# A change to a kernel

A Trainium2 kernel in raw Bass. Each change is traced through the code before it is run; then its result is given, and at the end why.

## The inputs

From the reference program:

~~~python
D_MODEL = 1024
BATCH = 1
SEQ = 512
DEPTH = 1
CTX_LEN = 256
GRID_W = 64
N_HEADS = 8
QK_NOPE = 64
QK_ROPE = 32
QK_DIM = QK_NOPE + QK_ROPE
V_DIM = 64
Q_LORA = 384
KV_LORA = 256
ATTN_WIDTH = N_HEADS * V_DIM
ROPE_THETA = 10000.0
ROPE_AXIS_PAIRS = QK_ROPE // 4
Q_BLOCK = 128
SSM_WIDTH = 512
SSM_GROUP = 16
SSM_GROUPS = SSM_WIDTH // SSM_GROUP
SSM_STATE = 64
FFN_HIDDEN = 2816
CONV_W = 3
N_BRANCH = 2
EPS = 1e-6
IN_SPLITS = (Q_LORA, Q_LORA + KV_LORA, Q_LORA + KV_LORA + QK_ROPE,
             Q_LORA + KV_LORA + QK_ROPE + SSM_WIDTH)
IN_WIDTH = Q_LORA + KV_LORA + QK_ROPE + SSM_WIDTH + N_BRANCH * D_MODEL
kernel_name = "hybrid_mla_s5_convffn_prefix_ctx"
~~~

The reference program's inputs, by name, type and shape:

~~~text
x: float32 [1, 512, 1024]
c: float32 [1, 1024]
ctx: float32 [1, 256, 1024]
c_ctx: float32 [1024]
w_mod: float32 [1, 1024, 6144]
b_mod: float32 [1, 6144]
norm1_g: float32 [1, 1024]
norm2_g: float32 [1, 1024]
w_in: float32 [1, 1024, 3232]
q_a_g: float32 [1, 384]
w_uq: float32 [1, 384, 768]
kv_a_g: float32 [1, 256]
w_ukv: float32 [1, 256, 1024]
q_norm_g: float32 [1, 96]
k_norm_g: float32 [1, 96]
w_o_attn: float32 [1, 512, 1024]
lam_re_f: float32 [1, 32, 64]
lam_im_f: float32 [1, 32, 64]
log_dt_f: float32 [1, 32]
c_re_f: float32 [1, 32, 16, 64]
c_im_f: float32 [1, 32, 16, 64]
lam_re_b: float32 [1, 32, 64]
lam_im_b: float32 [1, 32, 64]
log_dt_b: float32 [1, 32]
c_re_b: float32 [1, 32, 16, 64]
c_im_b: float32 [1, 32, 16, 64]
b_re: float32 [1, 32, 64, 16]
b_im: float32 [1, 32, 64, 16]
d_skip: float32 [1, 512]
w_glu: float32 [1, 512, 2048]
w_out: float32 [1, 1024, 1024]
w_up: float32 [1, 1024, 5632]
conv_w: float32 [1, 3, 5632]
conv_b: float32 [1, 5632]
w_down: float32 [1, 2816, 1024]
~~~

## The kernel

This version passes the check below. Parts that the changes do not touch are left out, as marked.

~~~python
from contextlib import ExitStack
import numpy as np
import concourse.bass as bass
from concourse import mybir
from concourse.alu_op_type import AluOpType as ALU
F32 = mybir.dt.float32
F32R = mybir.dt.float32r
I32 = mybir.dt.int32
ACT = mybir.ActivationFunctionType
AX = mybir.AxisListType
P = 128
D = 1024
KD = D // P
T = 512
C = 256
TT_N, CT_N = T // P, C // P
H, NOPE, ROPE, VD = 8, 64, 32, 64
QK = NOPE + ROPE
QL, KVL = 384, 256
SSM = 512
G, GC, NS = 32, 16, 64
NP = G // 2
L = 8
CK, CC = T // L, C // L
NK = CC + CK
NB, GB, PB = 4, 8, 4
FF = 2816
KF = FF // P
IN_W = QL + KVL + ROPE + SSM + 2 * D
U0 = QL + KVL + ROPE
GATE0 = U0 + SSM
PW = 2048
EPS = 1e-6
SCALE = QK ** -0.5
V_BMOD, V_N1, V_N2, V_DSKIP, V_QAG, V_KVAG = 0, 48, 56, 64, 68, 71
V_W0, V_W1, V_W2, V_CB = 73, 117, 161, 205
V_LAM, V_LDT, V_C, V_END = 249, 313, 345, 361
GATE_ORDER = ("gate", "mod2", "gate") * 4
EARLY_MOD2 = 8
STREAM = ["mod1"] * 2 + ["lat", "mod2", "lat", "mod2", "u"] + ["mod2"] * 3 + ["u"] + ["mod2"] * 2 + ["lat", "mod2"] + list(GATE_ORDER) + ["uq"] * 2 + ["ukv"] + ["glu"] * 4 \
    + ["wo"] * 2 + ["mod2"] * 4 + ["wout"] * 4 + ["up"] * 22 + ["down"] * 12
def positions():
    n_of, s_of, s_at, is_split = {}, {}, [], []
    s = 0
    for n, stage in enumerate(STREAM):
        n_of.setdefault(stage, []).append(n)
        split = not stage.startswith("mod")
        is_split.append(split)
        s_at.append(s)
        if split:
            s_of.setdefault(stage, []).append(s)
            s += 1
    return n_of, s_of, s_at, is_split
N_OF, S_OF, S_AT, IS_SPLIT = positions()
N_OF_SPLIT = [n for n in range(len(STREAM)) if IS_SPLIT[n]]
TILES = {"lat": 5, "u": 12, "lat2": 4, "gate": 16, "uq": 8, "ukv": 12, "glu": 16, "wo": 8, "wout": 8,
# ... lines 57 to 63 left out
    def __init__(self, eng, sem):
        self.eng, self.sem, self.base, self.local = eng, sem, 0, 0
    def __call__(self, ins):
        ins.then_inc(self.sem, 1)
        self.local += 1
    def wait(self):
        self.eng.wait_ge(self.sem, self.base + self.local)
    def step(self, ins):
        self(ins)
        self.wait()
    def enter(self, i, per_round):
        self.outer = self.base + self.local
        self.per_round = per_round
        self.base, self.local = self.outer + i * per_round, 0
    def leave(self, rounds):
        assert self.local == self.per_round, (self.local, self.per_round)
        self.base, self.local = self.outer + rounds * self.per_round, 0
def rope_tables():
    pos = np.arange(T)
    freqs = (10000.0 ** (-np.arange(ROPE // 4, dtype=np.float32) / (ROPE // 4))).astype(np.float32)
    row = (pos // 64).astype(np.float32)[:, None] * freqs
    col = (pos % 64).astype(np.float32)[:, None] * freqs
    ang = np.concatenate([row, col], axis=-1).astype(np.float64)
    return np.concatenate([np.cos(ang), np.sin(ang)], axis=-1).astype(np.float32)
def build(nc, a, out):
    ctx = ExitStack()
    with ctx:
        def sem(name):
            return ctx.enter_context(nc.semaphore(name))
        ORIGIN = 16512
        def at(name, kb, shape, dt=F32):
            return nc.alloc_sbuf_tensor_at(name, shape, dt, offset=ORIGIN + int(kb * 1024))
        raw = [at(f"raw{i}", 8 * i, [P, PW]) for i in range(2)]
# ... lines 97 to 101 left out
        def small(name, shape, dt=F32):
            t = at(name, o[0], shape, dt)
            n = 1
            for d in shape[1:]:
                n *= d
            o[0] += ((n * 4 + 31) // 32 * 32) / 1024
            assert o[0] <= 70.01, (name, o[0])
            return t
        ident = small("ident", [P, P])
        ones = small("ones", [P, P])
        VEC = small("VEC", [P, V_END])
# ... lines 113 to 115 left out
        LP = small("LP", [P, 2, 9, 32])
# ... lines 117 to 133 left out
        CP_ = [at("CP0", 146, [P, 2, 2, PB, 9 * GC]), at("CP1", 54, [P, 2, 2, PB, 9 * GC])]
        BP = at("BP", 155, [P, 2, 2, PB, P])
        bbd = at("bbd", 163, [P, 2, 2, PB, 32])
        E_ = [at("E0", 165, [P, 2, 8, NK]), at("E1", 48, [P, 2, 8, NK])]
        CT = at("CT", 171, [P, 2, 2, NP, GC])
        BB = at("BB", 175, [P, 2, 2, NP, GC])
# ... lines 140 to 144 left out
        TMP = at("TMP", 146, [P, 44, 32])
# ... lines 146 to 155 left out
        SBD = [at("SBD0", 126, [P, 2, PB, 2, CK]), at("SBD1", 191, [P, 2, PB, 2, CK])]
        U = at("U", 179, [P, GB, NK])
        Ub = at("Ub", 182, [P, GB, NK])
        W = at("W", 185, [P, 2, 2, PB, NK])
        Ysb = at("Ysb", 185, [P, GB, CK])
        zp = at("zp", 200, [P, 7, 2, 32])
        pt1 = at("pt1", 195, [P, 512])
        ytok = at("ytok", 187, [64, L, P])
        tmpC = at("tmpC", 197, [P, PB * 9 * GC])
        tmpA = at("tmpA", 197, [P, PB, NK])
        tmpB = at("tmpB", 198.5, [P, PB, NK])
        Kf = at("Kf", 190, [P, 15 * GC])
        gst = [at(f"gst{i}", 202 + 2 * i, [P, T]) for i in range(2)]
        kr = at("kr", 206, [P, 6, ROPE])
        y_hi = at("y_hi", 70, [P, 4, T], F32R)
        y_lo = at("y_lo", 78, [P, 4, T], F32R)
        sT = at("sT", 86, [P, KD, T])
        qT = at("qT", 102, [QK, H, T])
        V = at("V", 118, [P, 6, H * VD])
        kT = at("kT", 130, [QK, H, C + T])
        cq_hi = at("cq_hi", 86, [P, 3, T], F32R)
        cq_lo = at("cq_lo", 92, [P, 3, T], F32R)
        ckv_hi = at("ckv_hi", 158, [P, 2, C + T], F32R)
        ckv_lo = at("ckv_lo", 164, [P, 2, C + T], F32R)
        gload = [at(f"gload{i}", 154 + 2 * i, [P, T]) for i in range(4)]
        sg = [at(f"sg{i}", 162 + 2 * i, [P, T]) for i in range(2)]
        qsb = at("qsb", 170, [P, TT_N, H, QK])
        ksb = at("ksb", 182, [P, 6, H, QK])
        sqt = [at(f"sqt{i}", 200 + 2 * i, [P, T]) for i in range(2)]
        tq = at("tq", 130, [P, 4, 512])
        qkg = at("qkg", 204, [P, 2, QK])
        rope = at("rope", 204.75, [P, TT_N, 32])
        stq = at("stq", 205.25, [P, 2, 80])
        stq3 = at("stq3", 206.75, [P, 6])
        Pm = [at(f"Pm{i}", 170 + 3 * i, [P, C + T]) for i in range(2)]
        PT = [at(f"PT{i}", 176 + 3 * i, [P, 6, P]) for i in range(2)]
# ... lines 192 to 210 left out
        ps = ctx.enter_context(nc.psum_tensor("ps", [P, 8, 512], F32))
        bank = [ps[:, i, :] for i in range(8)]
        u_dram = nc.dram_tensor("u_scratch", (C + T, SSM), F32, kind="Internal").ap()
        kf_dram = nc.dram_tensor("kf_scratch", (NB, P, 15 * GC), F32, kind="Internal").ap()
        xT_dram = nc.dram_tensor("xT_scratch", (P, KD, T), F32, kind="Internal").ap()
        gate_dram = nc.dram_tensor("gate_scratch", (16, P, T), F32, kind="Internal").ap()
        def rows(w):
            return w.rearrange("(k p) n -> p k n", p=P)
# ... lines 219 to 221 left out
        def width(stage, p):
            return {"lat": (2048, 2048, 1280)[p] if stage == "lat" else 0, "uq": 1152,
                    "down": (2048, 2048, 1536)[p % 3]}.get(stage, 2048)
# ... lines 225 to 249 left out
        def down_part(pair, kk, buf):
            n = (8, 8, 6)[kk]
            return buf[:, 0:n * 256].rearrange("p (k n) -> p k n", k=n), w_down_v[:, 8 * kk:8 * kk + n, bass.ds(pair * 256, 256)]
        def sems(names):
            return [sem(n) for n in names.split()]
# ... lines 255 to 269 left out
        v_mm, v_read, state_ready, y_mm, y_evac = sems("v_mm v_read state_ready y_mm y_evac")
# ... lines 271 to 273 left out
        q_sq, sq_used, v_copy, q_ready, k_ready, qk_T, qk_A, qk_D = sems("q_sq sq_used v_copy q_ready k_ready qk_T qk_A qk_D")
        sg_ready, sgs_ready, s_ready = sems("sg_ready sgs_ready s_ready")
        s_mm, max_ready, exp_ready, p_T, pt_A, pt_D, o_mm, o_evac = sems("s_mm max_ready exp_ready p_T pt_A pt_D o_mm o_evac")
# ... lines 277 to 281 left out
        def transfers(stage):
            return 2 if stage in ("glu", "up") else 1
        def raw_in_count(n):
            return 16 * sum(transfers(STREAM[m]) for m in range(n % 2, n + 1, 2))
# ... lines 286 to 296 left out
            tiles_through[N_OF["glu"][p_]] = TILE0["glu"] + 4 * p_ + 4
            tiles_through[N_OF["wout"][p_]] = TILE0["wout"] + 2 * p_ + 2
        for p_ in range(22):
            tiles_through[N_OF["up"][p_]] = TILE0["up"] + 2 * p_ + 2
        def wait_used(eng, n):
            if STREAM[n] == "mod1":
                return eng.wait_ge(mod1_pe, n + 1)
            if STREAM[n] == "mod2":
                return eng.wait_ge(mod2_used, N_OF["mod2"].index(n) + 1)
            if STREAM[n] == "down":
                p = n - N_OF["down"][0]
# ... lines 308 to 313 left out
        def split_hi(act, s):
            n = N_OF_SPLIT[s]
            w = width(STREAM[n], N_OF[STREAM[n]].index(n))
            act.wait_ge(raw_in[n % 2], raw_in_count(n))
            if s >= 2:
                wait_used(act, N_OF_SPLIT[s - 2])
            else:
                act.wait_ge(mod1_pe, 3 + s)
            act.activation(whi[s % 2][:, 0:w], raw[n % 2][:, 0:w], ACT.Copy).then_inc(hi_ready, 1)
        def split_lo(dve, s):
            n = N_OF_SPLIT[s]
            w = width(STREAM[n], N_OF[STREAM[n]].index(n))
            dve.wait_ge(hi_ready, s + 1)
            if s < 2:
                dve.wait_ge(mod1_pe, 5 + s)
            dve.tensor_tensor(wlo[s % 2][:, 0:w], raw[n % 2][:, 0:w], whi[s % 2][:, 0:w].bitcast(F32),
                              ALU.subtract).then_inc(lo_ready, 1)
        def qk_tile(i):
            if i < H:
                return qT[:, i, :], T
            h, part = (i - H) // 2, (i - H) % 2
            return (kT[:, h, T:], C) if part else (kT[:, h, 0:T], T)
        block = ctx.enter_context(nc.Block())
        @block.sync
        def _(sp):
            def load(n, p=None):
                stage = STREAM[n]
                p = N_OF[stage].index(n) if p is None else p
                if n >= 2:
                    if IS_SPLIT[n - 2]:
                        sp.wait_ge(lo_ready, S_AT[n - 2] + 1)
                    else:
                        wait_used(sp, n - 2)
                for dst, src in parts(stage, p, raw[n % 2]):
                    sp.dma_start(dst, src).then_inc(raw_in[n % 2], 16)
            def load_down(n, pair, kk):
                sp.wait_ge(lo_ready, S_AT[n - 2] + 1)
                dst, src = down_part(pair, kk, raw[n % 2])
                sp.dma_start(dst, src).then_inc(raw_in[n % 2], 16)
            def load_mod1(p, buf, signal):
                for dst, src in parts("mod1", p, buf):
                    sp.dma_start(dst, src).then_inc(signal, 16)
            sp.dma_start(VEC[:, :], a["vectors"]).then_inc(vec_ready, 16)
            load_mod1(0, raw[0], raw_in[0])
# ... lines 358 to 362 left out
            for n in range(N_OF["lat"][0], N_OF["uq"][0]):
                if n == N_OF["gate"][0]:
                    for i in range(4):
                        sp.wait_ge(u_out[i], 16 * 3)
                    for j in range(L):
                        sp.dma_start(ustage[0:NK, L - 1 - j, :],
                                     u_dram.rearrange("(k j) c -> j k c", j=L)[j]).then_inc(utok_in, 16)
                load(n)
                if n == N_OF["lat"][0]:
                    sp.dma_start(Bld[:, :, :, :], a["b"]).then_inc(b_in, 16)
                    sp.dma_start(CT[:, :, :, :, :], a["c_states"]).then_inc(c_in, 16)
                    sp.wait_ge(xT_ready, KD)
                    sp.dma_start(xT_dram, xT[:, :, :]).then_inc(xT_out, 16)
            for n in N_OF["uq"] + N_OF["ukv"]:
                load(n)
            sp.wait_ge(y_mm, NB)
            sp.wait_ge(state_ready, 2 * NB)
            sp.wait_ge(xT_out, 16)
            sp.dma_start(xT[:, :, :], xT_dram).then_inc(xT_back, 16)
            for n in range(N_OF["glu"][0], N_OF["up"][2]):
                load(n)
            n0 = N_OF["up"][0]
            with sp.Fori(1, 11) as i:
                for j in range(2):
                    sp.wait_ge(lo_ready, S_AT[n0] + 2 * i + j - 1)
                    for dst, src in parts("up", 2 * i + j, raw[(n0 + j) % 2]):
                        sp.dma_start(dst, src).then_inc(raw_in[(n0 + j) % 2], 16)
            n0 = N_OF["down"][0]
            for j in range(2):
                load_down(n0 + j, 0, j)
            sp.wait_ge(lo_ready, S_AT[n0] + 1)
            dst, src = down_part(0, 2, raw[(n0 + 2) % 2])
            sp.dma_start(dst, src).then_inc(raw_in[(n0 + 2) % 2], 16)
            for j in range(3):
                load_down(n0 + 3 + j, 1, j)
            with sp.Fori(1, 2) as i:
                for j in range(6):
                    sp.wait_ge(lo_ready, S_AT[n0] + 6 * i + j - 1)
                    dst, src = down_part(2 * i + j // 3, j % 3, raw[(n0 + j) % 2])
                    sp.dma_start(dst, src).then_inc(raw_in[(n0 + j) % 2], 16)
            for pair in range(4):
                sp.wait_ge(ost_ready, pair + 1)
# ... lines 405 to 409 left out
        def _(pool):
# ... lines 411 to 417 left out
            def tt(o_, x_, y_, op):
                return pool.tensor_tensor(o_, x_, y_, op)
            def ts(o_, x_, s1, s2=None, op0=ALU.mult, op1=ALU.add):
                if s2 is None:
                    return pool.tensor_scalar(o_, x_, s1, None, op0)
                return pool.tensor_scalar(o_, x_, s1, s2, op0, op1)
            def stt_(o_, x_, s, y_, op0, op1):
                ch.step(ts(TMP[:, 43, :], x_, s, None, op0))
                return tt(o_, TMP[:, 43, :], y_, op1)
            pool.wait_ge(vec_ready, 16)
            tmp = [TMP[:, k, :] for k in range(44)]
            def dm(v):
                return v.rearrange("p (d m) -> p d m", d=2)
            def exp(y, x, s):
                xc, n, f, q = s
                ch.step(ts(xc, x, -87.0, 88.0, ALU.max, ALU.min))
                ch.step(ts(n, xc, 1.4426950408889634, 12582912.0, ALU.mult, ALU.add))
                ch.step(ts(n, n, -12582912.0, None, ALU.add))
                ch.step(stt_(f, n, -0.693359375, xc, ALU.mult, ALU.add))
                ch.step(stt_(f, n, 2.12194440e-4, f, ALU.mult, ALU.add))
                ch.step(ts(q, f, 1.0 / 5040))
                for c_ in (1.0 / 720, 1.0 / 120, 1.0 / 24, 1.0 / 6, 0.5, 1.0):
                    ch.step(stt_(q, q, c_, f, ALU.add, ALU.mult))
                ch.step(ts(n.bitcast(I32), n, 8388608.0, 127.0 * 8388608.0))
                ch.step(stt_(y, q, 1.0, n, ALU.add, ALU.mult))
                ch.step(stt_(y, x, -87.0, y, ALU.is_ge, ALU.mult))
# ... lines 444 to 465 left out
            def cmul(o_, x_, y_, t, shape=None):
                b_ = (lambda v: v.to_broadcast(shape)) if shape else (lambda v: v)
                ch(tt(o_[0], x_[0], b_(y_[0]), ALU.mult))
                ch(tt(t[0], x_[1], b_(y_[1]), ALU.mult))
                ch(tt(o_[1], x_[1], b_(y_[0]), ALU.mult))
                ch(tt(t[1], x_[0], b_(y_[1]), ALU.mult))
                ch.wait()
                ch(tt(o_[0], o_[0], t[0], ALU.subtract))
                ch(tt(o_[1], o_[1], t[1], ALU.add))
                ch.wait()
# ... lines 476 to 526 left out
            def mul(o_, x_, y_, shape):
                ch(pool.tensor_tensor(o_, x_.to_broadcast(shape), y_.to_broadcast(shape), ALU.mult))
            def turn(d, part, pairs, forward):
                v = LP[:, part, 0:9, :].rearrange("p q (d m) -> p d m q", d=2)[:, d, pairs, :]
                return (v if forward else v[:, :, ::-1])
            for b in range(NB):
# ... lines 533 to 556 left out
                CP, E = CP_[b % 2], E_[b % 2]
# ... lines 558 to 624 left out
            def load_gate(t):
                pool.dma_start(gload[t % 4][:, :], gate_dram[8 + t if t < 8 else t - 8]).then_inc(gload_in[t % 4], 16)
# ... lines 627 to 640 left out
        def _(act):
# ... lines 642 to 645 left out
            def sum_squares(t, src):
                return act.activation(junk[:, :], src, ACT.Square, accum_out=stv[:, t:t + 1])
            def mod1_row(p):
                act.wait_ge(mod1_pe, p + 1)
                act.activation(mrow[:, 256 * p:256 * p + 256], bank[6 + p % 2][0:2, 0:256], ACT.Copy).then_inc(mrow_ready, 1)
# ... lines 651 to 681 left out
            def lat_tile(t, i, dst, width_, gain):
                act.wait_ge(tile_done, t + 1)
                if i >= 2:
                    act.wait_ge(stat_mm, i - 1)
                src = bank[6 + t % 2][:, 0:width_]
                act.activation(gst[i % 2][:, 0:width_], src, ACT.Square).then_inc(sq_lat, 1)
                act.activation(dst, src, ACT.Identity, scale=VEC[:, gain:gain + 1]).then_inc(tile_free, 1)
            lat_tiles = [(cq[:, 0, :], T, V_QAG), (cq[:, 1, :], T, V_QAG + 1), (cq[:, 2, :], T, V_QAG + 2),
                         (ckv[:, 0, C:], T, V_KVAG), (ckv[:, 0, 0:C], C, V_KVAG),
# ... lines 691 to 696 left out
            for t in range(12):
# ... lines 698 to 701 left out
                act.wait_ge(tile_done, t0 + t + 1)
                act.activation(ust[t % 4][:, :], bank[(t0 + t) % 2 + 6][:, 0:256], ACT.Copy).then_inc(tile_free, 1)
                act.wait_ge(tile_free, t0 + t + 1)
                act.dma_start(u_dram[P * (t % 6):P * (t % 6) + P, 256 * (t // 6):256 * (t // 6) + 256],
                              ust[t % 4][:, :]).then_inc(u_out[t % 4], 16)
            t0 = TILE0["lat2"]
            for i, (dst, width_) in enumerate(((krT[:, C:], T), (krT[:, 0:C], C))):
                act.wait_ge(tile_done, t0 + i + 1)
                act.activation(dst, bank[6 + (t0 + i) % 2][0:ROPE, 0:width_], ACT.Copy).then_inc(tile_free, 1)
            for i in range(2):
                lat_tile(t0 + 2 + i, 5 + i, *lat_tiles[5 + i])
                if i == 0:
                    split_hi(act, S_OF["gate"][0])
            def group_order(b):
                act.activation(utok[0:NK, b, :].rearrange("p (g j c) -> p g j c", g=GB, j=L),
                               ustage[0:NK, :, P * b:P * b + P].rearrange("p j (g c) -> p g j c", c=GC),
                               ACT.Copy).then_inc(ug_A, 1)
            act.wait_ge(kr_T, 1)
            act.activation(kr[:, :, :].rearrange("p t r -> p (t r)"), bank[5][:, 0:6 * ROPE], ACT.Copy).then_inc(kr_ready, 1)
            act.wait_ge(utok_in, 16 * L)
            group_order(1)
            group_order(3)
            def gate_tile(m, t):
                if m >= 2:
                    act.wait_ge(gate_out[m % 2], 16 * (m // 2))
                act.wait_ge(tile_done, t + 1)
                act.activation(gst[m % 2][:, :], bank[6 + t % 2][:, :], ACT.Sigmoid).then_inc(tile_free, 1)
                act.wait_ge(tile_free, t + 1)
                act.dma_start(gate_dram[m], gst[m % 2][:, :]).then_inc(gate_out[m % 2], 16)
            act.wait_ge(ug_A, 2)
            act.wait_ge(ug_D, 2)
            for b in range(NB):
                t = TILE0["gate"] + 4 * b
                for i in range(2):
                    act.wait_ge(u_T, 2 * b + 1 + i)
                    act.activation(U[:, 4 * i:4 * i + 4, :].rearrange("p g k -> p (g k)"), bank[i][:, 0:4 * NK], ACT.Copy).then_inc(u_evacA, 1)
                act.wait_ge(bp_T, b + 1)
                for d in range(2):
                    act.activation(WinT[:, 0, d].rearrange("p m n -> p (m n)"), bank[2 + d][:, :], ACT.Copy).then_inc(winT_A, 1)
                split_hi(act, S_OF["gate"][2 * b] + 1)
                act.wait_ge(bp_ready, 2 * b + 1)
                if b:
                    act.wait_ge(t_mm, b)
                for g2 in range(2):
                    half = slice(64 * g2, 64 * g2 + 64)
                    act.activation(bbd[half, :, :, :, GC * g2:GC * g2 + GC].rearrange("p r d m c -> p (r d) m c"),
                                   BB[half, :, :, PB * b:PB * b + PB, :].rearrange("p r d m c -> p (r d) m c"),
                                   ACT.Copy).then_inc(bbd_ready, 1)
                if b == 0:
                    act.wait_ge(stat_mm, 7)
# ... lines 752 to 762 left out
                if b == NB - 1:
                    act.wait_ge(cp_ready, NB + 1)
                    act.activation(cq_hi[:, :, :], cq[:, :, :], ACT.Copy).then_inc(prep_hi, 1)
                    act.wait_ge(state_ready, 2 * NB)
                    act.activation(ckv_hi[:, :, :], ckv[:, :, :], ACT.Copy).then_inc(prep_hi, 1)
                act.wait_ge(y_mm, b + 1)
                act.activation(Ysb[:, :, :].rearrange("p g k -> p (g k)"), bank[0][:, :], ACT.Copy).then_inc(y_evac, 1)
                act.wait_ge(y_T, b + 1)
                act.activation(ytok[:, :, 0:64].rearrange("p j (g c) -> p g j c", c=GC),
                               bank[1][0:64, :].rearrange("p (g j c) -> p g j c", g=4, j=L), ACT.Copy).then_inc(ytok_A, 1)
                act.wait_ge(y_T2, b + 1)
                act.activation(utok[:, b, 0:L * CK].rearrange("p (j k) -> p j k", j=L), bank[3][:, :].rearrange("p (j k) -> p j k", j=L),
# ... lines 775 to 777 left out
            for r, name in enumerate(("q_norm_g", "k_norm_g")):
                act.dma_start(qkg[:, r, :], a[name].rearrange("(o n) -> o n", o=1).to_broadcast([P, QK])).then_inc(attn_consts_in, 16)
            act.dma_start(rope[:, :, :], a["rope"].rearrange("(t p) n -> p t n", p=P)).then_inc(attn_consts_in, 16)
            t0 = TILE0["uq"]
            for t in range(8):
# ... lines 783 to 788 left out
                act.activation(qsb[:, t % 4, 4 * (t // 4):4 * (t // 4) + 4, :].rearrange("p h d -> p (h d)"),
                               bank[4 + t % 4][:, 0:384], ACT.Copy).then_inc(tile_free, 1)
            t0 = TILE0["ukv"]
            split_hi(act, S_OF["glu"][0])
            for t in range(12):
# ... lines 794 to 796 left out
                act.activation(sqt[t % 2][:, 0:256].rearrange("p (h e) -> p h e", h=4), nope, ACT.Square).then_inc(q_sq, 1)
                act.activation(ksb[:, t // 2, 4 * (t % 2):4 * (t % 2) + 4, 0:NOPE], nope, ACT.Copy).then_inc(tile_free, 1)
            s0 = S_OF["glu"][0]
            def split_hi_at(s_first, k, i, rounds, wait_sem, wait_value):
                s = s_first + k
                n = N_OF_SPLIT[s]
                act.wait_ge(raw_in[n % 2], raw_in_count(n) + 16 * transfers(STREAM[n]) * (rounds // 2) * i)
                act.wait_ge(wait_sem, wait_value)
                w = width(STREAM[n], N_OF[STREAM[n]].index(n))
                act.activation(whi[s % 2][:, 0:w], raw[n % 2][:, 0:w], ACT.Copy).then_inc(hi_ready, 1)
            t0 = TILE0["glu"]
            for p in range(4):
                split_hi(act, s0 + p + 1)
                for mi in range(2):
                    m = 2 * p + mi
                    act.wait_ge(tile_done, t0 + 2 * m + 2)
                    if m >= 2:
                        act.wait_ge(s_ready, m - 1)
                    act.activation(sg[m % 2][:, :], bank[4 + (2 * m + 1) % 4][:, :], ACT.Sigmoid).then_inc(sg_ready, 1)
            for i in range(0, 24, 2):
                act.wait_ge(qk_T, i + 1)
                dst, w = qk_tile(i)
                act.activation(dst, bank[i % 4][0:QK, 0:w], ACT.Copy).then_inc(qk_A, 1)
            split_hi(act, S_OF["wo"][1])
            def exp(i):
                act.wait_ge(max_ready, i + 1)
                if i >= 2:
                    act.wait_ge(p_T, 2 * (i - 2) + 2)
                act.activation(Pm[i % 2][:, :], ps[:, 2 * (i % 2):2 * (i % 2) + 2, 0:384], ACT.Exp, scale=SCALE,
                               bias=smx[:, i % 4, 1:2], accum_out=smx[:, i % 4, 2:3]).then_inc(exp_ready, 1)
            exp(0)
            for i in range(4 * H):
                act.wait_ge(p_T, 2 * i + 2)
                if i >= 2:
                    act.wait_ge(o_mm, i - 1)
                act.activation(PT[i % 2][:, 3:6, :].rearrange("p a b -> p (a b)"), bank[5][:, 0:384], ACT.Copy).then_inc(pt_A, 1)
                if i + 1 < 4 * H:
                    exp(i + 1)
            for k in range(4):
                act.wait_ge(o_T, k + 1)
                act.activation(oT_hi[:, k, :], bank[k][:, :], ACT.Copy).then_inc(oT_hi_r, 1)
            for m in range(KD):
                if m == 4:
                    split_hi(act, S_OF["wout"][0])
                act.wait_ge(mg_f, m + 1)
                act.activation(mg_hi[:, m, :], mgf[m % 2][:, :], ACT.Copy).then_inc(mg_h, 1)
            for p in range(4):
                split_hi(act, S_OF["wout"][p] + 1)
# ... lines 845 to 857 left out
            def up_round(i, j, more):
# ... lines 859 to 868 left out
                act.wait_ge(act_f, f + 1)
                act.activation(act_hi[:, bass.ds(f, 1), :], cv[0][j][:, None, :], ACT.Copy).then_inc(act_h, 1)
            up_round(0, 0, True)
            up_round(0, 1, True)
# ... lines 873 to 879 left out
            def rows_out(pair, par):
                for mi in range(2):
                    act.wait_ge(xo_T, 2 * pair + mi + 1)
                    act.activation(ost[par][:, :, P * mi:P * mi + P],
                                   bank[2 * par + mi][:, :].rearrange("p (t n) -> p t n", t=TT_N),
                                   ACT.Copy).then_inc(ost_ready if mi else act_chain, 1)
            for p in range(11):
                split_hi(act, s0 + 1 + p)
# ... lines 888 to 895 left out
        def _(dve):
            ch = Chain(dve, dve_chain)
            V_ = dve
            def tt(o_, x_, y_, op):
                return V_.tensor_tensor(o_, x_, y_, op)
            def ts(o_, x_, s1, s2=None, op0=ALU.mult, op1=ALU.add):
                if s2 is None:
                    return V_.tensor_scalar(o_, x_, s1, None, op0)
                return V_.tensor_scalar(o_, x_, s1, s2, op0, op1)
            def stt_(o_, x_, s, y_, op0, op1):
                return V_.scalar_tensor_tensor(out=o_, in0=x_, scalar=s, in1=y_, op0=op0, op1=op1)
            def rsqrt(y, v, t):
                ch.step(ts(y.bitcast(I32), v.bitcast(I32), -0.5, 1597463007.0))
                for _ in range(3):
                    ch.step(stt_(t, y, -0.5, y, ALU.mult, ALU.mult))
                    ch.step(tt(t, t, v, ALU.mult))
                    ch.step(stt_(y, t, 1.5, y, ALU.add, ALU.mult))
            V_.wait_ge(consts_ready, 1)
            ch.step(V_.tensor_reduce(dmask[:, :], ident[:, :].rearrange("p (g c) -> p c g", c=GC), AX.X, ALU.add))
            def mod_panel(w, acc, r):
                for k in range(KD):
                    if k == 0:
                        ch.step(ts(acc, w[:, k, :], cs[:, k, r:r + 1]))
                    elif k < KD - 1:
                        ch.step(stt_(acc, w[:, k, :], cs[:, k, r:r + 1], acc, ALU.mult, ALU.add))
                    else:
                        return stt_(acc, w[:, k, :], cs[:, k, r:r + 1], acc, ALU.mult, ALU.add)
# ... lines 923 to 956 left out
            def mod2_panel(q, acc):
                n = N_OF["mod2"][q]
                V_.wait_ge(raw_in[n % 2], raw_in_count(n))
                mod_panel(raw[n % 2][:, :].rearrange("p (k n) -> p k n", k=KD), acc, 0).then_inc(mod2_used, 1)
# ... lines 961 to 984 left out
            for b in range(NB):
# ... lines 986 to 1009 left out
                for d in range(2):
# ... lines 1011 to 1014 left out
                    E = E_[b % 2]
# ... lines 1016 to 1033 left out
                    for r, (x1_, y1_, op) in enumerate(((wr, wi, ALU.add), (wi, wr, ALU.subtract))):
# ... lines 1035 to 1037 left out
                        for g2 in range(2):
                            half = slice(64 * g2, 64 * g2 + 64)
                            ins = tt(SBD[r][half, d, :, g2, :], tmpA[half, :, 0:CK], tmpB[half, :, 0:CK], op)
                            if r == 1 and g2 == 1:
                                ins.then_inc(state_ready, 1)
                                V_.wait_ge(state_ready, 2 * b + 1 + d)
                            else:
                                ch(ins)
                        ch.wait()
                split_lo(dve, S_OF["gate"][2 * b] + 2)
                if b + 1 < NB:
# ... lines 1049 to 1051 left out
                    else:
                        V_.wait_ge(y_mm, b)
                    CPn, pr, sh = CP_[(b + 1) % 2], slice(PB * (b + 1), PB * (b + 2)), [P, PB, 9, GC]
                    cr, ci = (CT[:, 1, r, pr, :][:, :, None, :].to_broadcast(sh) for r in range(2))
# ... lines 1056 to 1068 left out
                if b == NB - 1:
                    for i, (full, hi, lo) in enumerate(((cq, cq_hi, cq_lo), (ckv, ckv_hi, ckv_lo))):
                        V_.wait_ge(prep_hi, i + 1)
                        tt(lo[:, :, :], full[:, :, :], hi[:, :, :].bitcast(F32), ALU.subtract).then_inc(prep_lo, 1)
                V_.wait_ge(y_T, b + 1)
                V_.tensor_copy(ytok[:, :, 64:128].rearrange("p j (g c) -> p g j c", c=GC),
# ... lines 1075 to 1107 left out
            def qk_norm_part(m):
                if m == 0:
                    V_.wait_ge(sq_used, 20)
                    V_.wait_ge(kr_ready, 1)
                    V_.wait_ge(tile_free, TILE0["glu"])
                    ch.step(tt(sqt[0][:, 0:192].rearrange("p (t r) -> p t r", t=6), kr[:, :, :], kr[:, :, :], ALU.mult))
                    ch.step(V_.tensor_reduce(stq3[:, :], sqt[0][:, 0:192].rearrange("p (t r) -> p t r", t=6), AX.X, ALU.add))
# ... lines 1115 to 1154 left out
                    ch(tt(tk[2], r1, si, ALU.mult))
                    ch(tt(tk[3], r2, co, ALU.mult))
                    ch.wait()
                    ch(tt(r1, tk[0], tk[1], ALU.subtract))
                    ch.step(tt(r2, tk[2], tk[3], ALU.add))
                    tt(ksb[:, :, :, NOPE:], kr[:, :, None, :].to_broadcast([P, 6, H, ROPE]),
                       rk.to_broadcast([P, 6, H, ROPE]), ALU.mult).then_inc(k_ready, 1)
            t0 = TILE0["glu"]
            for m in range(KD):
                if m % 2 == 0:
                    split_lo(dve, S_OF["glu"][m // 2] + 1)
                qk_norm_part(m)
                V_.wait_ge(sgs_ready, m + 1)
                V_.wait_ge(tile_done, t0 + 2 * m + 1)
                tt(sT[:, m, :], bank[4 + (2 * m) % 4][:, :], sg[m % 2][:, :], ALU.mult).then_inc(s_ready, 1)
            for i in range(1, 24, 2):
                V_.wait_ge(qk_T, i + 1)
                dst, w = qk_tile(i)
                V_.tensor_copy(dst, bank[i % 4][0:QK, 0:w]).then_inc(qk_D, 1)
            split_lo(dve, S_OF["wo"][1])
            def row_max(i):
                V_.wait_ge(s_mm, i + 1)
                if i >= 4:
                    V_.wait_ge(exp_ready, i - 3)
                ch.step(V_.tensor_reduce(smx[:, i % 4, 0:1], ps[:, 2 * (i % 2):2 * (i % 2) + 2, 0:384], AX.XY, ALU.max))
                ts(smx[:, i % 4, 1:2], smx[:, i % 4, 0:1], -SCALE).then_inc(max_ready, 1)
            def o_out(i):
                h, q = i // 4, i % 4
                V_.wait_ge(exp_ready, i + 1)
                ch.step(V_.reciprocal(smx[:, i % 4, 3:4], smx[:, i % 4, 2:3]))
                V_.wait_ge(o_mm, i + 1)
                ts(otok[:, q, VD * h:VD * h + VD], bank[6 + i % 2][:, 0:VD], smx[:, i % 4, 3:4]).then_inc(o_evac, 1)
            def late_mod2_step(p, k):
                n = N_OF["mod2"][EARLY_MOD2 + NB + p]
# ... lines 1189 to 1211 left out
            for k in range(4):
                V_.wait_ge(oT_hi_r, k + 1)
                tt(oT_lo[:, k, :], bank[k][:, :], oT_hi[:, k, :].bitcast(F32), ALU.subtract).then_inc(oT_lo_r, 1)
            def merged_lo(m):
                V_.wait_ge(mg_h, m + 1)
                tt(mg_lo[:, m, :], mgf[m % 2][:, :], mg_hi[:, m, :].bitcast(F32), ALU.subtract).then_inc(mg_l, 1)
            t0 = TILE0["wo"]
            for m in range(KD):
# ... lines 1220 to 1246 left out
            for k in range(KD + 1):
# ... lines 1248 to 1251 left out
                if k >= 1:
                    V_.wait_ge(h2_h, k)
                    tt(h2_lo[:, k - 1, :], nh[(k - 1) % 2][:, :], h2_hi[:, k - 1, :].bitcast(F32), ALU.subtract).then_inc(h2_l, 1)
            s0, t0 = S_OF["up"][0], TILE0["up"]
            def up_round(i, j, more):
                f = 2 * i + j
                if more:
                    s = s0 + 1 + j
                    V_.wait_ge(hi_ready, s + 1 + 2 * i)
                    V_.tensor_tensor(wlo[s % 2][:, :], raw[N_OF_SPLIT[s] % 2][:, :], whi[s % 2][:, :].bitcast(F32),
                                     ALU.subtract).then_inc(lo_ready, 1)
                for v in range(2):
                    u_ = bank[4 + 2 * j + v]
# ... lines 1265 to 1272 left out
                tt(act_lo[:, bass.ds(f, 1), :], cv[0][j][:, None, :], act_hi[:, bass.ds(f, 1), :].bitcast(F32),
                   ALU.subtract).then_inc(act_l, 1)
            up_round(0, 0, True)
            up_round(0, 1, True)
# ... lines 1277 to 1298 left out
        def _(pe):
            def product(out_, wx, last=True, first=True):
                ins = None
                for i, (w_, x_) in enumerate(wx):
                    ins = pe.matmul(out_, w_, x_, start=(first and i == 0), stop=(last and i == len(wx) - 1))
                return ins
            def three(s_hi, s_lo, m_hi, m_lo):
                return [(s_hi, m_hi), (s_hi, m_lo), (s_lo, m_hi)]
            def tok(k, t):
                if t < CT_N:
                    return hc_hi[:, k, P * t:P * t + P], hc_lo[:, k, P * t:P * t + P]
                return h_hi[:, k, P * (t - CT_N):P * (t - CT_N) + P], h_lo[:, k, P * (t - CT_N):P * (t - CT_N) + P]
            def panel(s, k_tiles, w):
                pe.wait_ge(lo_ready, s + 1)
                return [b_[s % 2][:, 0:k_tiles * w].rearrange("p (k n) -> p k n", k=k_tiles) for b_ in (whi, wlo)]
            def mod1_products(p, buf, signal, value):
                pe.wait_ge(signal, value)
                if p >= 2:
                    pe.wait_ge(mrow_ready, p - 1)
                w = buf[:, :].rearrange("p (k n) -> p k n", k=KD)
                product(bank[6 + p % 2][0:2, 0:256], [(cs[:, k, :], w[:, k, :]) for k in range(KD)]).then_inc(mod1_pe, 1)
# ... lines 1320 to 1352 left out
            def next_tile(t):
                if t >= 2:
                    pe.wait_ge(tile_free, t - 1)
                return bank[6 + t % 2]
            def lat_products(t, out_, wh, wl, cols, x, ks):
                xh, xl = x
                for k in ks:
                    ins = product(out_, three(wh[:, k, cols], wl[:, k, cols], xh[:, k, :], xl[:, k, :]),
                                  first=k == 0, last=k == KD - 1)
                if KD - 1 in ks:
                    ins.then_inc(tile_done, 1)
# ... lines 1364 to 1369 left out
            def stat_job(i):
                pe.wait_ge(sq_lat, i + 1)
                if i < 3:
                    tiles, c0 = TT_N, TT_N * i
                else:
                    k, of_c = (i - 3) // 2, (i - 3) % 2
                    tiles, c0 = (CT_N, 12 + 6 * k) if of_c else (TT_N, 12 + 6 * k + CT_N)
                for tt_ in range(tiles):
                    ins = pe.matmul(bank[4][:, c0 + tt_:c0 + tt_ + 1], gst[i % 2][:, P * tt_:P * tt_ + P], ones[:, 0:1], start=True, stop=True)
                ins.then_inc(stat_mm, 1)
# ... lines 1380 to 1402 left out
            def gate_products(m, t):
                wh, wl = panel(S_OF["gate"][m // 2], KD, 256)
                col = P * (m % 2)
                product(next_tile(t), [q_ for k in range(KD) for q_ in three(
                    wh[:, k, col:col + P], wl[:, k, col:col + P], h_hi[:, k, :], h_lo[:, k, :])]).then_inc(tile_done, 1)
            for b in range(NB):
# ... lines 1409 to 1465 left out
                pe.wait_ge(kf_ready, b + 1)
                pe.wait_ge(state_ready, 2 * b + 2)
                pe.wait_ge(sbd_zero, 4)
                pe.wait_ge(tt_in, 16 * L * (b + 1))
                for m in range(PB):
# ... lines 1471 to 1473 left out
                    for g2 in range(2):
                        g = 2 * m + g2
                        ins = pe.matmul(bank[0][:, CK * g:CK * g + CK], TTm[:, g, :], U[:, g, CC:], start=False, stop=g2 == 1)
                ins.then_inc(y_mm, 1)
                pe.wait_ge(y_evac, b + 1)
                for g in range(GB):
# ... lines 1480 to 1486 left out
            def token_tile(n_):
                if n_ in (2, 3):
                    pe.wait_ge(tile_free, TILE0["uq"])
                elif n_ >= 4:
                    pe.wait_ge(tile_free, TILE0["uq"] + n_ - 3)
                if n_ >= 12:
                    pe.wait_ge(v_copy, n_ - 11)
                return bank[4 + n_ % 4]
# ... lines 1495 to 1502 left out
            for tt_ in range(CT_N + TT_N):
                for half in range(2):
                    product(token_tile(8 + 2 * tt_ + half), [q_ for k in range(2) for q_ in three(
                        ckv_hi[:, k, P * tt_:P * tt_ + P], ckv_lo[:, k, P * tt_:P * tt_ + P],
                        wh[:, k, 512 * half:512 * half + 512], wl[:, k, 512 * half:512 * half + 512])]).then_inc(tile_done, 1)
            pe.wait_ge(mod2_used, EARLY_MOD2 + NB)
            for q in range(2):
                ins = pe.matmul(bank[0][:, q:q + 1], utok[:, NB - 1, 512 + P * q:640 + P * q], ones[:, 0:1], start=True, stop=True)
            ins.then_inc(mod2_mm, 1)
            pe.wait_ge(yprep_lo, NB)
            for p in range(4):
                wh, wl = panel(S_OF["glu"][p], 4, 512)
                for mi in range(2):
                    m = 2 * p + mi
                    if m < 2:
                        pe.wait_ge(v_copy, 10 + 2 * m)
                    if m >= 2:
                        pe.wait_ge(s_ready, m - 1)
                        pe.wait_ge(sg_ready, m - 1)
                    for v in range(2):
                        col = 256 * v + P * mi
                        product(bank[4 + (2 * m + v) % 4], [q_ for k in range(4) for q_ in three(
                            wh[:, k, col:col + P], wl[:, k, col:col + P], y_hi[:, k, :], y_lo[:, k, :])]).then_inc(tile_done, 1)
            pe.wait_ge(q_ready, 1)
            for i in range(24):
                if i == H:
                    pe.wait_ge(k_ready, 1)
                if i >= 4:
                    pe.wait_ge(qk_D if i % 2 else qk_A, (i - 4) // 2 + 1)
                if i < H:
                    src = [qsb[:, tt_, i, :] for tt_ in range(TT_N)]
                else:
                    h, part = (i - H) // 2, (i - H) % 2
                    src = [ksb[:, tt_, h, :] for tt_ in ((4, 5) if part else (0, 1, 2, 3))]
                for j, s_ in enumerate(src):
                    ins = pe.transpose(bank[i % 4][0:QK, P * j:P * j + P], s_, ident[:, :])
                ins.then_inc(qk_T, 1)
            def scores(i):
                h, q = i // 4, i % 4
                if i >= 2:
                    pe.wait_ge(exp_ready, i - 1)
                for j in range(2):
                    ins = pe.matmul(bank[2 * (i % 2) + j][:, 0:384], qT[:, h, P * q:P * q + P],
                                    kT[:, h, 384 * j:384 * j + 384], start=True, stop=True)
                ins.then_inc(s_mm, 1)
            def turn_probs(i):
                pe.wait_ge(exp_ready, i + 1)
                for half in range(2):
                    if i >= 1:
                        pe.wait_ge(pt_A if half else pt_D, i)
                    for j in range(3):
                        ins = pe.transpose(bank[4 + half][:, P * j:P * j + P],
                                           Pm[i % 2][:, P * (3 * half + j):P * (3 * half + j) + P], ident[:, :])
                    ins.then_inc(p_T, 1)
            def weigh_values(i):
                h = i // 4
                pe.wait_ge(pt_D, i + 1)
                pe.wait_ge(pt_A, i + 1)
                if i >= 2:
                    pe.wait_ge(o_evac, i - 1)
                product(bank[6 + i % 2][:, 0:VD], [(PT[i % 2][:, kt, :], V[:, kt, VD * h:VD * h + VD]) for kt in range(6)]).then_inc(o_mm, 1)
            pe.wait_ge(qk_A, 12)
            pe.wait_ge(qk_D, 12)
            pe.wait_ge(s_ready, KD)
            scores(0)
            for i in range(4 * H):
                if i + 1 < 4 * H:
                    scores(i + 1)
                turn_probs(i)
                if i >= 1:
                    weigh_values(i - 1)
            weigh_values(4 * H - 1)
            pe.wait_ge(o_evac, 4 * H)
            for k in range(4):
                for q in range(TT_N):
                    ins = pe.transpose(bank[k][:, P * q:P * q + P], otok[:, q, P * k:P * k + P], ident[:, :])
                ins.then_inc(o_T, 1)
            for p in range(2):
# ... lines 1581 to 1591 left out
            def square_sums(m):
                pe.wait_ge(sqx_ready, m + 1)
                for q in range(TT_N):
                    ins = pe.matmul(bank[0][:, TT_N * m + q:TT_N * m + q + 1], sqx[:, m, P * q:P * q + P], ones[:, 0:1], start=True, stop=True)
                return ins
# ... lines 1597 to 1620 left out
            def up_panel(i, j):
                s = s0 + j
                pe.wait_ge(lo_ready, s + 1 + 2 * i)
                return [b_[s % 2][:, :].rearrange("p (k v n) -> p k v n", k=KD, v=2) for b_ in (whi, wlo)]
            def up_products(i, j):
                wh, wl = up_panel(i, j)
                for v in range(2):
                    product(bank[4 + 2 * j + v], [q_ for k in range(KD) for q_ in three(
                        wh[:, k, v, :], wl[:, k, v, :], h2_hi[:, k, :], h2_lo[:, k, :])]).then_inc(tile_done, 1)
# ... lines 1630 to 1644 left out
            def turn_out(pair):
                for mi in range(2):
                    pe.wait_ge(xo_ready, 2 * pair + mi + 1)
                    if pair >= 2 and mi == 0:
                        pe.wait_ge(ost_ready, pair - 1)
                    for tt_ in range(TT_N):
                        ins = pe.transpose(bank[2 * (pair % 2) + mi][:, P * tt_:P * tt_ + P],
                                           xo[pair % 2][:, mi, P * tt_:P * tt_ + P], ident[:, :])
                    ins.then_inc(xo_T, 1)
# ... lines 1654 to 1674 left out
NAMES = ["x", "ctx", "w_mod", "w_in", "w_uq", "w_ukv", "q_norm_g", "k_norm_g", "w_o_attn", "w_glu", "w_out", "w_up", "w_down"]
def vector_columns(one):
    def cols(v):
        return v.reshape(-1, P).T
    def pair_states(v):
        return v.reshape(NP, 2, NS).reshape(NP, P).T
    parts = [cols(one[n]) for n in ("b_mod", "norm1_g", "norm2_g", "d_skip", "q_a_g", "kv_a_g")]
    parts += [cols(one["conv_w"][w]) for w in range(3)] + [cols(one["conv_b"])]
    parts += [pair_states(one[n]) for n in ("lam_re_f", "lam_im_f", "lam_re_b", "lam_im_b")]
    parts += [pair_states(np.repeat(one[n], NS)) for n in ("log_dt_f", "log_dt_b")]
    parts += [one[n].reshape(P, KD) for n in ("c", "c_ctx")]
    return np.ascontiguousarray(np.concatenate(parts, axis=1))
def kernel(**inputs):
# ... lines 1688 to 1699 left out
    a = {name[3:]: nc.dram_tensor(name, v.shape, F32, kind="ExternalInput").ap() for name, v in arrays.items()}
    out = nc.dram_tensor("out_x", (T, D), F32, kind="ExternalOutput").ap()
# ... lines 1702 to 1705 left out
~~~

## The check

Each version is built for the chip and then run in the instruction-level simulator with its race detector on. The run must end, and the outputs must be finite and agree with the reference within bounds. A version can fail by a data race, a semaphore race, a deadlock, NaN or inf, wrong values, a read of memory that it has not written, or a refusal by the build. The simulator fills memory that was never written with NaN and refuses most reads of bytes that still belong to an earlier tile.

## Change 1, to the kernel above

~~~diff
--- before.py
+++ after.py
@@ -170,9 +170,11 @@
         y_hi = at("y_hi", 70, [P, 4, T], F32R)
         y_lo = at("y_lo", 78, [P, 4, T], F32R)
         sT = at("sT", 86, [P, KD, T])
-        qT = at("qT", 102, [QK, H, T])
+        q_hi = at("q_hi", 102, [QK, H, T], F32R)
+        q_lo = at("q_lo", 48, [QK, H, T], F32R)
         V = at("V", 118, [P, 6, H * VD])
-        kT = at("kT", 130, [QK, H, C + T])
+        k_hi = at("k_hi", 130, [QK, H, C + T], F32R)
+        k_lo = [at(f"k_lo{h}", kb, [QK, C + T], F32R) for h, kb in enumerate((74, 77, 80, 83, 200, 203, 162, 165))]
         cq_hi = at("cq_hi", 86, [P, 3, T], F32R)
         cq_lo = at("cq_lo", 92, [P, 3, T], F32R)
         ckv_hi = at("ckv_hi", 158, [P, 2, C + T], F32R)
@@ -330,9 +332,10 @@
                               ALU.subtract).then_inc(lo_ready, 1)
         def qk_tile(i):
             if i < H:
-                return qT[:, i, :], T
+                return q_hi[:, i, :], q_lo[:, i, :], T
             h, part = (i - H) // 2, (i - H) % 2
-            return (kT[:, h, T:], C) if part else (kT[:, h, 0:T], T)
+            keys = slice(T, C + T) if part else slice(0, T)
+            return k_hi[:, h, keys], k_lo[h][:, keys], C if part else T
         block = ctx.enter_context(nc.Block())
         @block.sync
         def _(sp):
@@ -375,11 +378,12 @@
                     sp.dma_start(xT_dram, xT[:, :, :]).then_inc(xT_out, 16)
             for n in N_OF["uq"] + N_OF["ukv"]:
                 load(n)
-            sp.wait_ge(y_mm, NB)
-            sp.wait_ge(state_ready, 2 * NB)
+            for n in range(N_OF["glu"][0], N_OF["wout"][0]):
+                load(n)
+            sp.wait_ge(s_mm, 4 * H)
             sp.wait_ge(xT_out, 16)
             sp.dma_start(xT[:, :, :], xT_dram).then_inc(xT_back, 16)
-            for n in range(N_OF["glu"][0], N_OF["up"][2]):
+            for n in range(N_OF["wout"][0], N_OF["up"][2]):
                 load(n)
             n0 = N_OF["up"][0]
             with sp.Fori(1, 11) as i:
@@ -813,10 +817,10 @@
                     if m >= 2:
                         act.wait_ge(s_ready, m - 1)
                     act.activation(sg[m % 2][:, :], bank[4 + (2 * m + 1) % 4][:, :], ACT.Sigmoid).then_inc(sg_ready, 1)
-            for i in range(0, 24, 2):
+            for i in range(24):
                 act.wait_ge(qk_T, i + 1)
-                dst, w = qk_tile(i)
-                act.activation(dst, bank[i % 4][0:QK, 0:w], ACT.Copy).then_inc(qk_A, 1)
+                hi, _, w = qk_tile(i)
+                act.activation(hi, bank[i % 4][0:QK, 0:w], ACT.Copy).then_inc(qk_A, 1)
             split_hi(act, S_OF["wo"][1])
             def exp(i):
                 act.wait_ge(max_ready, i + 1)
@@ -1167,10 +1171,10 @@
                 V_.wait_ge(sgs_ready, m + 1)
                 V_.wait_ge(tile_done, t0 + 2 * m + 1)
                 tt(sT[:, m, :], bank[4 + (2 * m) % 4][:, :], sg[m % 2][:, :], ALU.mult).then_inc(s_ready, 1)
-            for i in range(1, 24, 2):
-                V_.wait_ge(qk_T, i + 1)
-                dst, w = qk_tile(i)
-                V_.tensor_copy(dst, bank[i % 4][0:QK, 0:w]).then_inc(qk_D, 1)
+            for i in range(24):
+                V_.wait_ge(qk_A, i + 1)
+                hi, lo, w = qk_tile(i)
+                tt(lo, bank[i % 4][0:QK, 0:w], hi.bitcast(F32), ALU.subtract).then_inc(qk_D, 1)
             split_lo(dve, S_OF["wo"][1])
             def row_max(i):
                 V_.wait_ge(s_mm, i + 1)
@@ -1528,7 +1532,7 @@
                 if i == H:
                     pe.wait_ge(k_ready, 1)
                 if i >= 4:
-                    pe.wait_ge(qk_D if i % 2 else qk_A, (i - 4) // 2 + 1)
+                    pe.wait_ge(qk_D, i - 3)
                 if i < H:
                     src = [qsb[:, tt_, i, :] for tt_ in range(TT_N)]
                 else:
@@ -1542,8 +1546,9 @@
                 if i >= 2:
                     pe.wait_ge(exp_ready, i - 1)
                 for j in range(2):
-                    ins = pe.matmul(bank[2 * (i % 2) + j][:, 0:384], qT[:, h, P * q:P * q + P],
-                                    kT[:, h, 384 * j:384 * j + 384], start=True, stop=True)
+                    rows_, keys = slice(P * q, P * q + P), slice(384 * j, 384 * j + 384)
+                    ins = product(bank[2 * (i % 2) + j][:, 0:384], three(
+                        q_hi[:, h, rows_], q_lo[:, h, rows_], k_hi[:, h, keys], k_lo[h][:, keys]))
                 ins.then_inc(s_mm, 1)
             def turn_probs(i):
                 pe.wait_ge(exp_ready, i + 1)
@@ -1561,8 +1566,7 @@
                 if i >= 2:
                     pe.wait_ge(o_evac, i - 1)
                 product(bank[6 + i % 2][:, 0:VD], [(PT[i % 2][:, kt, :], V[:, kt, VD * h:VD * h + VD]) for kt in range(6)]).then_inc(o_mm, 1)
-            pe.wait_ge(qk_A, 12)
-            pe.wait_ge(qk_D, 12)
+            pe.wait_ge(qk_D, 24)
             pe.wait_ge(s_ready, KD)
             scores(0)
             for i in range(4 * H):
~~~

### Trace

1. The diff, hunk by hunk.
- Buffers: `qT` becomes `q_hi` (102) and `q_lo` (48); `kT` becomes `k_hi` (130) and eight `k_lo` buffers at 74, 77, 80, 83, 200, 203, 162, 165.
- `qk_tile` returns high part, low part and width.
- Sync queue: glu, wo and late mod2 loads come before the `xT` reload, which now waits for `s_mm` 32 instead of `y_mm`/`state_ready`; the loads from wout on follow.
- ACT: all 24 tiles are copied to the high part, `qk_A` reaching 24.
- DVE: 24 subtractions, `qk_D` reaching 24.
- PE transposes: bank reuse waits for `qk_D` i-3.
- Scores: each bank takes three F32R products instead of one F32 product.
- PE: one wait `qk_D` 24 replaces the two waits for 12.

2. Sizes. `q_hi` and `q_lo` are 8*512*4 = 16 KiB: 102..118 and 48..64. `k_hi` is 8*768*4 = 24 KiB: 130..154. Each `k_lo` is 768*4 = 3 KiB: 74..86 for heads 0 to 3, 200..206 for heads 4 and 5, 162..168 for heads 6 and 7. `V` is 118..130. None of the new ranges meet each other, `V`, `Pm`/`PT` (170..182), `sT` (86..102) or `gload` (154..162). Nothing passes the highest address already used, since `kr` ends at 206.75.

3. Does `q_lo` destroy live bytes at 48..64? `E1` takes 2*8*96*4 = 6 KiB, 48..54, and `CP1` 9 KiB, 54..63. The moved reload suggests that `xT` lies there; its allocation is left out. PE issues the attention transposes after the SSM products and the glu products. DVE writes `q_lo` only after `qk_A`, which follows `qk_T`. The Trainium skill's TensorE page says that matmuls start and complete in program order, so a completed transpose has the y products behind it, and these waited for `state_ready` and `kf_ready`. DVE's own earlier work on those buffers precedes the wait for `kf_ready`/`state_ready` chains. The old `xT_out` transfer had to be finished before `E1`/`CP1` reused its bytes; that particular guard is left out. No printed line shows a conflict.

4. Can the `xT` reload overwrite `q_lo` too early? `scores(i)` ends with `ins.then_inc(s_mm, 1)` once per i, i = 0..31. Value 32 arrives when the last score product completes. With in-order completion every read of `q_lo` has ended, and the writes ended before `pe.wait_ge(qk_D, 24)`. The DRAM side still has `sp.wait_ge(xT_out, 16)`. The reload is ordered against both.

5. Can the sync queue now block attention? Glu0 waits for the low part of stream position n-2, uq 1; glu1 for ukv; glu2 and glu3 for glu0 and glu1; wo0 and wo1 for glu2 and glu3. The four mod2 loads then wait for wo0, wo1, and the first two late mod2 uses. All four are issued before the `s_mm` wait, so panels consumed during attention do not depend on that wait. `wout[0]` is split by ACT at m == 4 of the merge, after attention. The consumer of `xT_back` and `late_mod2_step` are left out. In the printed attention loops nothing waits for `xT_back`, so no cycle forms.

6. Does loading glu before `y_mm` endanger `raw`? The transfers go to `raw[n % 2]`, and `load` waits for `lo_ready` of n-2. That subtraction waited for `hi_ready`, so both readers of the old panel are finished. `uq` and `ukv` already used the same slots ahead of the removed waits, and the counts of `raw_in` do not change with the order of a reload on another semaphore.

7. Transposes by hand. i = 0..3 fill banks 0..3. ACT waits `qk_T` 1, copies bank 0 to `q_hi`, `qk_A` = 1; DVE waits for 1, reads bank 0 and `q_hi`, `qk_D` = 1. At i = 4 PE waits `qk_D` 1, and DVE's read was after ACT's, so bank 0 is free. At i = 12 it waits for 9, tile 8 being bank 0's last user. At i = 23 it waits for 20, tile 19, bank 3. ACT may run ahead on other banks only. Total 24 matches the final PE wait. Scores reach banks 0..3 only after 24 DVE reads, each behind its ACT read.

8. Does the slower chain deadlock at i = 4? DVE reaches its loop after eight `qk_norm_part` and glu multiplications. These need glu tiles, which PE issued before the transposes, and sigmoids, which ACT issued before its copies. `k_ready` comes from the same DVE stretch, before its first low part. PE at i == H can therefore proceed.

9. `k_lo` at 74..86 covers `y_hi`/`y_lo`. Their last readers are the glu products; the first `k_lo` write is at i = 8, behind `qk_T` 9. In-order PE completion settles it. At i = 8 `y_hi` has no later printed reader.

10. `k_lo` at 200..206 covers `sqt`, `qkg`, `rope` and `stq`, up to 205.875. Tile 16 is head 4, transposed after `k_ready`; that increment belongs to DVE's last normalisation instruction, and DVE itself writes the low part. The ACT squares in `sqt` precede `sq_used` 20, awaited by part 0. `kr` begins at 206, exactly past head 5. The gate stores read `gst` at 202..206 earlier; the wait that let `qkg` and `rope` be loaded over them is left out, but later normalisation already depends on it.

11. `k_lo` at 162..168 covers `sg` and the old `ckv` parts. DVE reads `sg` for m = 7 before starting its low loop, and its first write there, at i = 20, waits for `qk_A` 21, which is behind PE's wait for `qk_D` 17; Pool's part precedes `sgs_ready` 8. `ckv` products come before glu on PE. Buffers allocated in the left-out lines, `otok` and `smx` among them, have no printed addresses, so no overlap with them can be asserted.

12. Does `tq` (130..138) meet `k_hi`? ACT writes `k_hi` from i = 8, after `k_ready`, so DVE's scratch use is over. `q_hi` at i < 8 lies at 102 and is untouched by it.

13. Are the values and operands legal? Tile i = 8 + 2h writes keys 0..511, tile 9 + 2h keys 512..767, into both parts: all 768 columns are written before scores read 0..383 and 384..767. ACT and DVE both read PSUM and write SBUF. DVE has one PSUM input and one SBUF input, both starting at partition 0. The `bitcast(F32)` read matches `split_lo`. Matmul operands are both F32R, K = 96, N = 384, inside one 2 KiB bank.

14. `product` gives start on the first of three and stop on the last, for each bank separately. Sum hi*hi + hi*lo + lo*hi drops only the lo*lo term, as the other products built with `three` do. `ins` is the last matmul of j = 1, so `s_mm` covers both banks, and the `exp_ready` i-1 wait still protects reuse.

15. Weighing: no printed line gives a fault. The riskiest access is `q_lo` over `xT`'s bytes with the delayed reload, closed by `sp.wait_ge(s_mm, 4 * H)`. The remaining doubt is in the unprinted addresses and the unprinted `xT_back` wait. The forecast is a pass.

Verdict before the run: it passes the check (chance of passing: 80 in 100).

### Result

The version passed the check.

## Why change 1 passed

A near version failed with a data race:

~~~text
RaceCondition: Single-core race (core 0)
WRITE(k_hi_136) without proper synchronization with prior op WRITE(k_lo4_141) which is DVE instruction #539, but this WRITE is only synchronized with DVE instructions through #537.
Prior Instruction I-3314 : DVE TensorTensor wait:S[qk_A]>=17 out=[dt.float32r@k_lo4_141_set:[[768, 96], [1, 512]]] in=[dt.float32@ps_set:[[4096, 96], [1, 512]], dt.float32@k_hi_136_set+3072:[[6144, 96], [1, 512]]] op=AluOpType.subtract  update:S[qk_D]++1
[cut]
~~~

From that version to this one:

~~~diff
--- before.py
+++ after.py
@@ -175,5 +175,5 @@
         V = at("V", 118, [P, 6, H * VD])
         k_hi = at("k_hi", 130, [QK, H, C + T], F32R)
-        k_lo = [at(f"k_lo{h}", kb, [QK, C + T], F32R) for h, kb in enumerate((74, 77, 80, 83, 146, 149, 162, 165))]
+        k_lo = [at(f"k_lo{h}", kb, [QK, C + T], F32R) for h, kb in enumerate((74, 77, 80, 83, 200, 203, 162, 165))]
         cq_hi = at("cq_hi", 86, [P, 3, T], F32R)
         cq_lo = at("cq_lo", 92, [P, 3, T], F32R)
~~~

The easiest place to break is the address list of `k_lo`, because `k_hi` fills 130..154 with 3 KiB per head. In the near version `k_lo4` lay at 146..149, over head 5 (145..148) and head 6 (148..151) of `k_hi`; `k_lo5` lay at 149..152.

The message names the DVE write of `k_lo4` that waits for `qk_A` 17, which is tile 16, at 146..148. The `k_hi` write it met is likely ACT's copy of tile 18, keys 0..511 of head 5, at 145..147. For that tile PE waits `pe.wait_ge(qk_D, i - 3)`, value 15, so only DVE's tile 14 is known finished. That fits "only synchronized with DVE instructions through #537" against #539. That wait protects a PSUM bank and does not order this `k_hi` write behind the `k_lo4` write of tile 16. A stronger wait would not help, since both buffers must stay live for the scores.

The passing line puts heads 4 and 5 at 200 and 203, disjoint from `k_hi`. The last printed users there before them, `sqt`, `qkg`, `rope` and `stq`, are finished by `pe.wait_ge(k_ready, 1)` at `i == H`, because `k_ready` comes from DVE's last normalisation instruction. The deciding rule, that overlapping writes on two engines need an ordering, is what the message enforces.

The trace in hindsight. The forecast was right. Step 2 decided it by laying out every `k_lo` range against `k_hi` at 130..154, and step 10 closed the new home at 200..206 with `k_ready`. Recounted, 6 KiB for heads 4 and 5 ends at 206, where `kr` begins.



Steps 3, 5, 10 and 11 rest partly on left-out lines: where `xT` lies and who waits for `xT_back`, the load of `qkg` and `rope` over `gst`, Pool's use of `sg`, and unprinted buffers such as `otok` and `smx`. The result settles these in the simulator: no race and no deadlock was reported. On a chip it is not run.

To carry over. When a change adds low-part buffers at fixed SBUF addresses beside a large live tensor, add up each range in KiB against every buffer live at the same time; a wait that frees a PSUM bank does not order writes to overlapping SBUF bytes that come after the increment it counts.
